# A change to a kernel

A Trainium2 kernel in Tile. Each change is traced through the code before it is run; then its result is given, and at the end why.

## The inputs

From the reference program:

~~~python
D_MODEL = 2048
BATCH = 1
SEQ = 512
DEPTH = 1
N_META = 16
CONV_W = D_MODEL // 2
N_CONV_GROUPS = 16
CONV_K = 3
RWKV_W = D_MODEL // 2
HEAD_N = 64
N_RWKV_HEADS = RWKV_W // HEAD_N
DECAY_LORA = 96
AAA_LORA = 96
GATE_LORA = 256
D_FF = 5632
FFN_K = 3
RMS_EPS = 1e-6
GN_EPS = 64e-5
DECAY_SCALE = math.exp(-0.5)
CONV_COLS = 3 * CONV_W
RWKV_COLS = 3 * RWKV_W + DECAY_LORA + AAA_LORA + GATE_LORA
IN_COLS = CONV_COLS + RWKV_COLS
kernel_name = "hymba_conv_rwkv7_hybrid_layer"
_drawn_inputs = setup_inputs
def setup_inputs(seed: int = 0) -> dict:
    key = jax.random.key(seed)
    ks = jax.random.split(key, 24)
    f32 = jnp.float32
    nrm = lambda k, shape, s: jax.random.normal(k, shape, f32) * s
    d = D_MODEL
    return {
        "x": nrm(ks[0], (BATCH, SEQ, d), 1.0),
        "meta_tokens": nrm(ks[1], (N_META, d), 1.0),
        "g_pre_mix": 1.0 + nrm(ks[2], (d,), 0.05),
        "w_in": nrm(ks[3], (d, IN_COLS), d ** -0.5),
        "conv_w": nrm(ks[4], (CONV_K, CONV_W), CONV_K ** -0.5),
        "mu_rwkv": jax.random.uniform(ks[5], (RWKV_COLS,), f32, 0.1, 0.9),
        "w_decay_up": nrm(ks[6], (DECAY_LORA, RWKV_W), 0.1 * DECAY_LORA ** -0.5),
        "w0": nrm(ks[7], (RWKV_W,), 0.5) - 0.5,
        "a_up": nrm(ks[8], (AAA_LORA, RWKV_W), 0.1 * AAA_LORA ** -0.5),
        "a0": nrm(ks[9], (RWKV_W,), 0.1),
        "g_up": nrm(ks[10], (GATE_LORA, RWKV_W), GATE_LORA ** -0.5),
        "k_k": 0.85 + nrm(ks[11], (RWKV_W,), 0.05),
        "k_a": 1.0 + nrm(ks[12], (RWKV_W,), 0.05),
        "r_k": nrm(ks[13], (N_RWKV_HEADS, HEAD_N), 0.1),
        "ln_x_w": 1.0 + nrm(ks[14], (RWKV_W,), 0.05),
        "ln_x_b": nrm(ks[15], (RWKV_W,), 0.02),
        "w_out": nrm(ks[16], (CONV_W + RWKV_W, d), (CONV_W + RWKV_W) ** -0.5),
        "g_post_mix": 1.0 + nrm(ks[17], (d,), 0.05),
        "g_pre_ffn": 1.0 + nrm(ks[18], (d,), 0.05),
        "w_gate_up": nrm(ks[19], (d, 2 * D_FF), d ** -0.5),
        "conv_ffn": nrm(ks[20], (FFN_K, D_FF), FFN_K ** -0.5),
        "w_down": nrm(ks[21], (D_FF, d), D_FF ** -0.5),
        "g_post_ffn": 1.0 + nrm(ks[22], (d,), 0.05),
    }
def setup_inputs(seed=0):
    import zlib
    import numpy as np
    out = dict(_drawn_inputs(seed))
    spreads = {}
    factors = {'w_decay_up': 8.0,
     'a_up': 3.415,
     'a0': 2.672,
     'k_k': 8.0,
     'ln_x_w': 3.116,
     'ln_x_b': 7.673}
    for name, (base, spread) in spreads.items():
        noise = np.random.default_rng([zlib.crc32(name.encode()), seed]).standard_normal(out[name].shape)
        drawn = base * np.exp(spread * noise) if base else spread * noise
        out[name] = __import__('jax').numpy.asarray(drawn.astype(out[name].dtype))
    for name, factor in factors.items():
        out[name] = (out[name] * factor).astype(out[name].dtype)
    return out
~~~

## The kernel

This version passes the check below.

~~~python
import math
import concourse.bass as bass
import concourse.tile as tile
from concourse import mybir
F32 = mybir.dt.float32
F32R = mybir.dt.float32r
AF = mybir.ActivationFunctionType
ALU = mybir.AluOpType
AX = mybir.AxisListType
PSUM = bass.MemoryType.PSUM
DRAM = bass.MemoryType.DRAM
D = 2048
SEQ = 512
META = 16
L = SEQ + META
KT = D // 128
CW = 1024
NP = 8
C = 32
NC = 17
LP = NC * C
T0 = META - 2
TY = L - T0
FF = 5632
NF = FF // 128
GF = 4
NG = NF // GF
EPS = 1e-6
GN_EPS = 64e-5
DS = math.exp(-0.5)
COLS = {}
NCOL = 0
for _n, _w in (("g_pre", KT), ("mu", 28), ("w0", NP), ("a0", NP), ("k_k", NP), ("k_a", NP), ("r_k", NP),
               ("lnw", NP), ("lnb", NP), ("conv_w", 3 * NP), ("g_post", KT), ("g_ffn", KT),
               ("conv_ffn", 3 * NF), ("g_post_ffn", KT)):
    COLS[_n] = NCOL
    NCOL += _w
T_WD, T_AD, T_GD, T_K, T_R, T_V, T_CC, T_CH, T_CB = 0, 1, 2, 4, 12, 20, 28, 36, 44
NT_IN = 52
KORD = (0, 1, 2, 3, 4, 5, 6, 8, 9, 10, 11, 12, 13, 14, 15, 7)
HP = 2000
D1, D2, D3 = 1.8, 1.92, 2.05
LAG, LATE, RELAX = 7, 6, 0
FP = ((0, 4, 8), (0, 2, 4, 8, 10))
RQ = 2
FP_ = 3
UV = 1
NS = 3.42
F3 = 0.8
PZ, MP = 512, 0
RB, WB = 3, 3
XB, N1, N2, N4, N5 = 12, 10, 5, 5, 20
PD1, PD2, PD3 = 4.19, 14.27, 1.82
ND, SD, ID, FC, LD, PO = 8.0, 19.28, 33.8, 0.68, 4.5, 7.0
def hymba(tc, I, out, ysp=None):
    nc = tc.nc
    V, S, G, PE, SP = nc.vector, nc.scalar, nc.gpsimd, nc.tensor, nc.sync
    from contextlib import ExitStack
    ctx = ExitStack()
    cp = ctx.enter_context(tc.tile_pool(name="cp", bufs=1))
    ap = ctx.enter_context(tc.tile_pool(name="ap", bufs=1))
    wp = ctx.enter_context(tc.tile_pool(name="wp", bufs=2))
    mp = ctx.enter_context(tc.tile_pool(name="mp", bufs=2, space=PSUM))
    dp = ctx.enter_context(tc.tile_pool(name="dp", bufs=1, space=DRAM))
    par = cp.tile([128, NCOL], F32, name="par")
    SP.dma_start(par, I["par"])
    cst = cp.tile([128, 256 + 64 + 32 + LP], F32, name="cst")
    z0 = cp.tile([128, 1], F32, name="z0")
    V.memset(z0, 0.0)
    S.activation(out=z0, in_=z0, func=AF.Copy, scale=1.0)
    ones = cst[:, 0:128]
    blk = cst[:, 128:256]
    gmask = cst[:, 256:320]
    amask = cst[:, 320:352]
    smask = cst[:, 352:352 + LP]
    omu = cp.tile([128, 28 + NP], F32, name="omu")
    V.tensor_scalar(out=omu[:, :28], in0=par[:, COLS["mu"]:COLS["mu"] + 28], scalar1=-1.0, scalar2=1.0,
                    op0=ALU.mult, op1=ALU.add)
    V.tensor_scalar(out=omu[:, 28:], in0=par[:, COLS["k_a"]:COLS["k_a"] + NP], scalar1=-1.0, scalar2=1.0,
                    op0=ALU.mult, op1=ALU.add)
    def pc(n, i):
        return par[:, COLS[n] + i:COLS[n] + i + 1]
    if ysp is None:
        ysp = dp.tile([KT, 128, TY], F32, name="ysp")
    def wload(src, into=None):
        raw = wp.tile([128, 512], F32, name="raw", bufs=RB)
        SP.dma_start(raw, src)
        hi, lo = into or (wp.tile([128, 512], F32R, name="whi", bufs=WB), wp.tile([128, 512], F32R, name="wlo", bufs=WB))
        S.copy(hi, raw)
        V.tensor_tensor(out=lo, in0=raw, in1=hi.bitcast(F32), op=ALU.subtract)
        return hi, lo
    def gemm(src, mov, spans, first=None, into=None, kept=None, parts=1):
        for ku in range(KT // 4):
            if kept is not None:
                hi, lo = kept[ku]
            else:
                hi, lo = wload(src[ku], into and into[ku]) if ku or first is None else first
            for k4 in range(4):
                k = ku * 4 + k4
                ws = slice(k4 * 128, k4 * 128 + 128)
                xh, xl = mov[k]
                for pi, (w, x) in enumerate(((hi, xh), (hi, xl), (lo, xh))):
                    for o, a, b in spans:
                        PE.matmul(o, w[:, ws], x[:, a:b], start=(k == 0 and pi == 0),
                                  stop=(k == KT - 1 and pi == 2))
                    if pi == 2 or parts == 3:
                        yield
    def run(g):
        for _ in g:
            pass
    def split(x, hi, lo, scale=None):
        if scale is None:
            S.copy(hi, x)
            V.tensor_tensor(out=lo, in0=x, in1=hi.bitcast(F32), op=ALU.subtract)
        else:
            S.activation(out=hi, in_=x, func=AF.Copy, scale=scale)
            V.scalar_tensor_tensor(out=lo, in0=x, scalar=scale, in1=hi.bitcast(F32), op0=ALU.mult, op1=ALU.subtract)
    def a_tiles(k, n):
        hi = ap.tile([128, L], F32R, name=f"ahi{k}")
        lo = ap.tile([128, L], F32R, name=f"alo{k}")
        return hi[:, :n], lo[:, :n]
    def rsqrt_guess(m, r, q):
        S.activation(out=r, in_=m, func=AF.Abs_reciprocal_sqrt)
        S.activation(out=q, in_=r, func=AF.Square)
        V.tensor_tensor(out=q, in0=m, in1=q, op=ALU.mult)
    def rms(ss, r, m, q, psp, tag, pb=2):
        n = r.shape[-1]
        ps = psp.tile([128, 512], F32, name="psn", tag=tag, bufs=pb)[:, :n]
        for i, x in enumerate(ss):
            PE.matmul(ps, ones, x, start=(i == 0), stop=(i == len(ss) - 1))
        V.tensor_scalar(out=m, in0=ps, scalar1=1.0 / D, scalar2=EPS, op0=ALU.mult, op1=ALU.add)
        rsqrt_guess(m, r, q)
        V.tensor_scalar(out=q, in0=q, scalar1=-0.5, scalar2=1.5, op0=ALU.mult, op1=ALU.add)
        V.tensor_tensor(out=r, in0=r, in1=q, op=ALU.mult)
    HL = ((0, 264), (264, 528))
    HY = ((0, 258), (258, TY))
    with tc.tile_pool(name="p1", bufs=1) as p1, tc.tile_pool(name="aux", bufs=2, space=PSUM) as aux, \
            tc.tile_pool(name="st", bufs=2, space=PSUM) as stp, tc.manual_schedule(engines={mybir.EngineType.PE}):
        SUV = []
        for i in range(3):
            t = p1.tile([128, 2, 2, 64], F32, name=f"SUV{i}")
            G.memset(t, 0.0)
            SUV.append(t)
        AT = p1.tile([128, 2, NC, C], F32, name="AT")
        xs = []
        ss = []
        for k in range(KT):
            xr = p1.tile([128, LP], F32, name="krv"[k % 3], bufs=2)[:, :L]
            SP.dma_start(xr, I["xT"][k])
            if k == 2:
                SP.dma_start(cst, I["cst"])
            if k == 0:
                first = wload(I["w_in"][0][0])
            hi, lo = a_tiles(k, L)
            split(xr, hi, lo, pc("g_pre", k))
            xs.append((hi, lo))
            sq = p1.tile([128, LP], F32, name=("sg", "al", "t1", "t2", "t3", "Pi")[k if k < 2 else 2 + k % 4])[:, :L]
            S.activation(out=sq, in_=xr, func=AF.Square)
            if k < 2:
                ss.append(sq)
            else:
                (G, V)[k % 2].tensor_tensor(out=ss[k % 2], in0=ss[k % 2], in1=sq, op=ALU.add)
        norm1 = []
        def inproj(t, halves, into=None):
            ps = mp.tile([128, 2, 512], F32, name="mps")
            yield from gemm(I["w_in"][t], xs, [(ps[:, i, :b - a], a, b) for i, (a, b) in enumerate(halves)],
                            first if t == 0 else None, into, None, 1 if t in (T_WD, T_AD) else FP_)
            return ps
        def evac(ps, t0, o, halves):
            rstd = norm1[0]
            if halves[0][1] - halves[0][0] == halves[1][1] - halves[1][0]:
                n = halves[0][1] - halves[0][0]
                a = halves[0][0]
                V.tensor_tensor(out=o[:, a - t0:a - t0 + 2 * n].rearrange("p (a b) -> p a b", a=2),
                                in0=ps[:, :, :n], in1=rstd[:, a:a + 2 * n].rearrange("p (a b) -> p a b", a=2),
                                op=ALU.mult)
            else:
                for i, (a, b) in enumerate(halves):
                    V.tensor_tensor(out=o[:, a - t0:b - t0], in0=ps[:, i, :b - a], in1=rstd[:, a:b], op=ALU.mult)
        def shift(ps, mi, o):
            z = p1.tile([128, L], F32, name="z", bufs=2)
            evac(ps, 0, z, HL)
            zm = p1.tile([128, L + 1], F32, name="zm")
            G.memset(zm[:, 0:1], 0.0)
            S.activation(out=zm[:, 1:], in_=z, func=AF.Copy, scale=pc("mu", mi))
            V.scalar_tensor_tensor(out=o, in0=z, scalar=omu[:, mi:mi + 1], in1=zm[:, :L], op0=ALU.mult, op1=ALU.add)
        def shifted(t, o):
            shift((yield from inproj(t, HL)), t, o)
        blkr = p1.tile([128, 128], F32R, name="blkr")
        V.tensor_copy(blkr, blk)
        def parts(x, hi, lo):
            split(x[:, :L], hi[:, :L], lo[:, :L])
            return hi, lo
        def blocksum(x):
            for a, b in HL:
                yield a, b, auxmm([(blkr, x[0]), (blkr, x[1])], a, b)
        def rtile(name):
            return p1.tile([128, LP], F32R, name=name)
        def auxmm(terms, a, b):
            ps = aux.tile([128, 512], F32, name="aux")
            for i, (w, x) in enumerate(terms):
                PE.matmul(ps[:, :b - a], w, x[:, a:b], start=(i == 0), stop=(i == len(terms) - 1))
            return ps[:, :b - a]
        xr_shape = [128, 2, 2, NC, 64]
        lox = []
        def lora_in(t):
            if t == T_WD:
                wad = p1.tile(xr_shape, F32R, name="XR", bufs=2).rearrange("p a b c d -> p (a b c d)")
                wd, ad = inproj(t, HL), inproj(T_AD, HL, [
                    (wad[:, 1024 * i:1024 * i + 512], wad[:, 1024 * i + 512:1024 * i + 1024]) for i in range(KT // 4)])
                for _ in range(KT):
                    next(wd)
                    yield
                    if _ >= LAG:
                        next(ad)
                        yield
                for _ in range(max(0, LAG - LATE)):
                    next(ad)
                    yield
                ps0 = yield from wd
                rstd = p1.tile([128, L], F32, name="rstd")
                m, q = p1.tile([128, LP], F32, name="t1"), p1.tile([128, LP], F32, name="t2")
                for a, b in HL:
                    rms([x[:, a:b] for x in ss], rstd[:, a:b], m[:, a:b], q[:, a:b], aux, "aux")
                norm1.append(rstd)
                both = p1.tile(xr_shape, F32R, name="XR", bufs=2).rearrange("p a b c d -> p (a b c d)")
                lox.extend([both[:, i * L:i * L + L] for i in (2 * n, 2 * n + 1)] for n in range(4))
                tb = p1.tile([128, 2 * C * C + C], F32, name="tb")
                o = tb[:, :L]
                shift(ps0, t, o)
                S.activation(out=o, in_=o, func=AF.Tanh)
                split(o, *lox[0])
                o = tb[:, L:2 * L]
                shift((yield from ad), T_AD, o)
                split(o, *lox[1])
            else:
                o = p1.tile([128, 2 * C * C + C], F32, name="tb")[:, :L]
                yield from shifted(t, o)
                S.activation(out=o, in_=o, func=AF.Sigmoid)
                split(o, *lox[2 + t - T_GD])
        lsp = [[dp.tile([128, L], F32, name=f"l{n}{P}") for n in range(4)] for P in range(NP)]
        def lora(P, n):
            m = 128 if n < 2 else 256
            i = (P + n) % 2
            w = p1.tile([128, 2, 9 - i, 64], F32R, name=f"BK{i}").rearrange("p a b c -> p (a b c)")
            raw, hi, lo = p1.tile([128, 256], F32, name="lr")[:, :m], w[:, :m], w[:, 512:512 + m]
            SP.dma_start(raw, I["lora"][P, :, 128 * n:128 * n + m])
            split(raw, hi, lo)
            terms = []
            for k in range(m // 128):
                x, ws = lox[n + k], slice(128 * k, 128 * k + 128)
                terms += [(hi[:, ws], x[0]), (hi[:, ws], x[1]), (lo[:, ws], x[0])]
            o = p1.tile([128, L], F32, name="lo")
            for a, b in HL:
                ps = auxmm(terms, a, b)
                if n < 2:
                    S.activation(out=o[:, a:b], in_=ps, func=AF.Sigmoid, bias=pc(("w0", "a0")[n], P))
                else:
                    S.copy(o[:, a:b], ps)
            SP.dma_start(lsp[P][n], o)
            yield (0.66 if n < 2 else 1.32), LD
        def chunked(x):
            return x.rearrange("p (c s) -> p c s", s=C)
        st = {}
        def rkv(P):
            for nm, T in (("k", T_K), ("r", T_R), ("v", T_V)):
                o = p1.tile([128, LP], F32, name=nm, bufs=2)
                G.memset(o[:, L:], 0.0)
                yield from shifted(T + P, o[:, :L])
                st[nm, P] = o
        def prep(P):
            s, p = P // 2, P % 2
            if p == 0:
                st["s", s] = (p1.tile([128, 2, 2, NC, 64], F32, name="XR", bufs=2),
                              p1.tile([128, 2, NC], F32, name="PC", bufs=2))
            XR, PC = st["s", s]
            k, r, v = st.pop(("k", P)), st.pop(("r", P)), st.pop(("v", P))
            sg = p1.tile([128, LP], F32, name="sg")
            G.memset(sg[:, L:], 0.0)
            SP.dma_start(sg[:, :L], lsp[P][0])
            al = p1.tile([128, LP], F32, name="al")
            G.memset(al[:, L:], 0.0)
            SP.dma_start(al[:, :L], lsp[P][1])
            cs = sg
            V.tensor_tensor_scan(out=cs, data0=smask, data1=sg, initial=0.0, op0=ALU.mult, op1=ALU.add)
            Pp = p1.tile([128, NC, C + 1], F32, name="PP")
            G.memset(Pp[:, :, 0:1], 1.0)
            S.activation(out=Pp[:, :, 1:], in_=chunked(cs), func=AF.Exp, scale=-DS)
            G.tensor_scalar(out=PC[:, p], in0=Pp[:, :, C], scalar1=1.0, scalar2=None, op0=ALU.mult)
            Pi = p1.tile([128, LP], F32, name="Pi")
            S.activation(out=Pi, in_=cs, func=AF.Exp, scale=DS)
            kk = p1.tile([128, LP], F32, name="kk")
            S.activation(out=kk, in_=k, func=AF.Copy, scale=pc("k_k", P))
            t1 = p1.tile([128, LP], F32, name="t1")
            S.activation(out=t1, in_=kk, func=AF.Square)
            bk = p1.tile([128, NC, 64], F32, name="bk")
            G.tensor_scalar(out=bk[:, :, C:], in0=chunked(al), scalar1=pc("k_a", P), scalar2=omu[:, 28 + P:29 + P],
                            op0=ALU.mult, op1=ALU.add)
            G.tensor_tensor(out=chunked(k), in0=chunked(k), in1=bk[:, :, C:], op=ALU.mult)
            x = parts(t1, rtile("t3"), rtile("t2"))
            yield 0, PD1
            t2 = p1.tile([128, LP], F32, name="t2")
            for a, b, ps in blocksum(x):
                V.tensor_scalar(out=t2[:, a:b], in0=ps, scalar1=1e-24, scalar2=None, op0=ALU.max)
            t3 = p1.tile([128, LP], F32, name="t3")
            rsqrt_guess(t2[:, :L], t3[:, :L], t1[:, :L])
            V.scalar_tensor_tensor(out=t3[:, :L], in0=kk[:, :L], scalar=-0.5, in1=t3[:, :L], op0=ALU.mult,
                                   op1=ALU.mult)
            V.scalar_tensor_tensor(out=kk[:, :L], in0=t1[:, :L], scalar=-3.0, in1=t3[:, :L], op0=ALU.add,
                                   op1=ALU.mult)
            G.tensor_tensor(out=al, in0=kk, in1=al, op=ALU.mult)
            for h in range(2):
                q = slice(64 * h, 64 * h + 64)
                V.scalar_tensor_tensor(out=XR[q, h, p, :, :C], in0=chunked(kk[q]), scalar=-1.0,
                                       in1=Pp[q, :, :C], op0=ALU.mult, op1=ALU.mult)
            for h in range(2):
                q = slice(64 * h, 64 * h + 64)
                G.tensor_tensor(out=XR[q, h, p, :, C:], in0=chunked(r[q]), in1=Pp[q, :, 1:], op=ALU.mult)
            V.tensor_tensor(out=bk[:, :, :C], in0=chunked(k), in1=chunked(Pi), op=ALU.mult)
            V.tensor_tensor(out=bk[:, :, C:], in0=chunked(al), in1=chunked(Pi), op=ALU.mult)
            br = p1.tile([128, LP], F32, name="t3")
            V.scalar_tensor_tensor(out=br[:, :L], in0=r[:, :L], scalar=pc("r_k", P), in1=k[:, :L], op0=ALU.mult, op1=ALU.mult)
            x = parts(br, rtile("t1"), rtile("t2"))
            yield 0.45, PD2
            for c0 in range(0, NC, 8):
                n = min(8, NC - c0)
                ps = aux.tile([128, 8, 64], F32, name="aux")
                for c in range(c0, c0 + n):
                    for h in range(2):
                        q = slice(64 * h, 64 * h + 64)
                        o = slice(64 - 64 * h, 128 - 64 * h)
                        PE.matmul(ps[o, c - c0], bk[q, c], XR[q, h, p, c], start=True, stop=True)
                for h in range(2):
                    o = slice(96 - 64 * h, 128 - 64 * h)
                    V.tensor_tensor(out=AT[32 - 32 * h:64 - 32 * h, p, c0:c0 + n], in0=ps[o, :n, :C],
                                    in1=amask[o].unsqueeze(1).to_broadcast([32, n, C]), op=ALU.mult)
                    o = slice(64 - 64 * h, 128 - 64 * h)
                    V.tensor_tensor(out=XR[o, h, p, c0:c0 + n], in0=ps[o, :n],
                                    in1=gmask[o].unsqueeze(1).to_broadcast([64, n, 64]), op=ALU.mult)
                yield 0.05 * n * 2, PD3
            for h in range(2):
                q = slice(64 * h, 64 * h + 64)
                G.tensor_tensor(out=XR[q, h, p, 1:], in0=XR[q, h, p, 1:],
                                in1=PC[q, p, :NC - 1].unsqueeze(2).to_broadcast([64, NC - 1, 64]), op=ALU.mult)
            b_ = br[:, :L]
            for a, b, ps in blocksum(x):
                V.tensor_tensor(out=b_[:, a:b], in0=ps, in1=v[:, a:b], op=ALU.mult)
            SP.dma_start(lsp[P][3], b_)
            bt = p1.tile([128, NC, 2, C], F32, name="bt", bufs=2)
            V.transpose(bt.rearrange("p c j s -> p (c j s)"), bk.rearrange("p c j -> p (c j)"))
            vt = p1.tile([128, LP], F32, name="vt", bufs=2)
            V.transpose(vt, v)
            st["m", P] = bt, vt
            yield 0.45, 0
        CH = ((0, 9), (9, NC))
        def moves(s, i):
            c0, c1 = CH[i]
            BK = p1.tile([128, 2, 9 - i, 64], F32, name=f"BK{i}")
            VT = p1.tile([128, 9 - i, 64], F32, name=f"VT{i}")
            for p in range(2):
                bt, vt = st["m", 2 * s + p]
                for q in range(4):
                    h, f = q // 2, (q % 2) * 32
                    r = slice(32 * q, 32 * q + 32)
                    for j in range(2):
                        o = 64 - 64 * h + 32 * j
                        S.copy(BK[o:o + 32, p, :c1 - c0, f:f + 32], bt[r, c0:c1, j])
                    o = 64 - 64 * h + 32 * p
                    S.copy(VT[o:o + 32, :c1 - c0, f:f + 32], chunked(vt[r])[:, c0:c1])
            d2 = st["d2", s]
            for h in range(2):
                for p in range(2):
                    q = (2 * h + p) * NC
                    SP.dma_start(AT[96 - 32 * h:128 - 32 * h, p, c0:c1], d2[q + c0:q + c1].rearrange("q s t -> s q t"))
            return BK, VT
        def ahead(s):
            st["f", s] = moves(s, 0)
            yield 0, SD
        def inverse(s):
            d1 = dp.tile([4 * NC, C, C], F32, name="d1", bufs=2)
            d2 = dp.tile([4 * NC, C, C], F32, name="d2", bufs=2)
            NQ = 4 * NC
            for h in range(2):
                SP.dma_start(d1[h * 2 * NC:(h + 1) * 2 * NC].rearrange("q s t -> s q t"),
                 AT[32 - 32 * h:64 - 32 * h].rearrange("s p c t -> s (p c) t"))
            H = C // 2
            tb = p1.tile([128, 2 * C * C + C], F32, name="tb")[:NQ]
            bb, tt = tb[:, :C * C + C], tb[:, C * C:]
            SP.dma_start(bb[:, :C * C], d1.rearrange("q s t -> q (s t)"))
            tm = p1.tile([128, 512], F32, name="tm")[:NQ]
            G.memset(tt[:, :C * C], 0.0)
            G.memset(tt[:, 0:C * C:C + 1], 1.0)
            def blocks(x):
                return x.rearrange("q (b e) -> q b e", b=2)[:, :, :H * C].rearrange("q b (s t) -> q b s t", s=H)[:, :, :, :H]
            def prod(o, a, b):
                nk, nj = b.shape[1], b.shape[2]
                ni = PZ // (nk * nj)
                for i in range(0, a.shape[1], ni):
                    m = tm[:, :PZ].rearrange("q (i j k) -> q i j k", i=ni, j=nj)
                    V.tensor_tensor(out=m, in0=b.rearrange("q k j -> q j k").unsqueeze(1).to_broadcast([NQ, ni, nj, nk]),
                                    in1=a[:, i:i + ni].unsqueeze(2).to_broadcast([NQ, ni, nj, nk]), op=ALU.mult)
                    V.tensor_reduce(out=o[:, i:i + ni], in_=m, axis=AX.X, op=ALU.add)
            bd, td = blocks(bb), blocks(tt)
            for j in range(H - 2, -1, -1):
                n = H - 1 - j
                m = tm[:, :2 * n * n].rearrange("q (b c j) -> q b c j", b=2, c=n)
                V.tensor_tensor(out=m, in0=td[:, :, j + 1:, j + 1:].rearrange("q b j c -> q b c j"),
                                in1=bd[:, :, j, j + 1:].unsqueeze(2).to_broadcast([NQ, 2, n, n]), op=ALU.mult)
                V.tensor_reduce(out=td[:, :, j, j + 1:], in_=m, axis=AX.X, op=ALU.add)
            bf = bb[:, :C * C].rearrange("q (s t) -> q s t", s=C)
            tf = tt[:, :C * C].rearrange("q (s t) -> q s t", s=C)
            Q = H // 2
            z = bf[:, H:, :H]
            prod(z[:, :, :Q], bf[:, :H, H:H + Q], tf[:, H:H + Q, H:H + Q])
            prod(z[:, :, Q:], bf[:, :H, H:], tf[:, H:, H + Q:])
            prod(tf[:, Q:H, H:], tf[:, Q:H, Q:H], z[:, Q:])
            prod(tf[:, :Q, H:], tf[:, :Q, :H], z)
            SP.dma_start(d2.rearrange("q s t -> q (s t)"), tt[:, :C * C])
            st["d2", s] = d2
            yield 0, ID
        def scan(s):
            XR, PC = st.pop(("s", s))
            BK, VT = zip(st.pop(("f", s)), moves(s, 1))
            yield 0, 0.5
            f = F3 if s == NP // 2 - 1 else 1
            yt = [p1.tile([128, L], F32, name="yt", bufs=4) for p in range(2)]
            for c in range(NC):
                cur, nxt = SUV[c % 3], SUV[(c + 1) % 3]
                for h in range(2):
                    o = 64 - 64 * h
                    for p in range(2):
                        G.tensor_scalar(out=cur[o:o + 32, h, p], in0=VT[c // 9][o + 32 * p:o + 32 * p + 32, c % 9], scalar1=1.0,
                                        scalar2=None, op0=ALU.mult)
                    if c == 0:
                        G.memset(cur[64 * h:64 * h + 64, h], 0.0)
                x0p = stp.tile([128, 2, 64], F32, name="st")
                for p in range(2):
                    for h in range(2):
                        PE.matmul(x0p[96 - 32 * h:128 - 32 * h, p], XR[:, h, p, c, :C], cur[:, h, p], start=True,
                                  stop=True)
                x0 = p1.tile([128, 2, 64], F32, name="x0", bufs=2)
                V.tensor_copy(x0[64:], x0p[64:])
                yield 0.2, D1 * f
                up = stp.tile([128, 2, 64], F32, name="st")
                for p in range(2):
                    for h in range(2):
                        i = slice(96 - 32 * h, 128 - 32 * h)
                        PE.matmul(up[96 - 64 * h:128 - 64 * h, p], AT[i, p, c], x0[i, p], start=True, stop=True)
                (V.tensor_copy if UV else S.copy)(cur[96:128, 0], up[96:128])
                V.tensor_copy(cur[32:64, 1], up[32:64])
                yield 0.2, D2 * f
                if c < NC - 1:
                    sp = stp.tile([128, 2, 64], F32, name="st")
                    for h in range(2):
                        q = slice(64 * h, 64 * h + 64)
                        o = slice(64 - 64 * h, 128 - 64 * h)
                        if c:
                            if not h:
                                s0 = p1.tile([128, 2, 64], F32, name="s0", bufs=2)
                            G.tensor_tensor(out=s0[q], in0=cur[q, h],
                                            in1=PC[q, :, c - 1].unsqueeze(2).to_broadcast([64, 2, 64]), op=ALU.mult)
                        for p in range(2):
                            PE.matmul(sp[q, p], BK[c // 9][o, p, c % 9], cur[o, h, p], start=True, stop=True)
                    for h in range(2):
                        q = slice(64 * h, 64 * h + 64)
                        if c:
                            V.tensor_tensor(out=nxt[q, h], in0=sp[q], in1=s0[q], op=ALU.add)
                        else:
                            V.tensor_copy(nxt[q, h], sp[q])
                yp = stp.tile([128, 2, C], F32, name="st")
                for p in range(2):
                    for h in range(2):
                        q = slice(64 * h, 64 * h + 64)
                        PE.matmul(yp[q, p], cur[:, h, p], XR[:, h, p, c, C:], start=True, stop=True)
                n = min(C, L - c * C)
                for p in range(2):
                    S.copy(yt[p][:, c * C:c * C + n], yp[:, p, :n])
                if c == CH[0][1] - 1:
                    st["half", s] = True
                yield 0.75, D3 * f
            for p in range(2):
                st["y", 2 * s + p] = yt[p]
        def norm(s):
            for p in range(2):
                yield from head_norm(2 * s + p, ("sg", "t1", "t2", "t3"))
        def head_norm(P, tags):
            def room(i, dtype=F32):
                return p1.tile([128, L if tags[i] == "lo" else LP], dtype, name=tags[i])
            ahead = P >= NP - 2
            if ahead:
                if P % 2:
                    t = p1.tile(xr_shape, F32, name="XR", bufs=2).rearrange("p a b c d -> p (a b c d)")
                else:
                    t = p1.tile([128, 2 * C * C + C], F32, name="tb")
                bv, g = t[:, :L], t[:, L:2 * L]
                SP.dma_start(bv, lsp[P][3])
                SP.dma_start(g, lsp[P][2])
            y = st.pop(("y", P))
            yc = room(0)[:, :L]
            x = parts(y, room(1, F32R), room(2, F32R))
            yield 0, NS
            for a, b, ps in blocksum(x):
                V.scalar_tensor_tensor(out=yc[:, a:b], in0=ps, scalar=-1.0 / 64, in1=y[:, a:b], op0=ALU.mult,
                                       op1=ALU.add)
            t1 = room(1)
            S.activation(out=t1[:, :L], in_=yc, func=AF.Square)
            x = parts(t1, room(3, F32R), room(2, F32R))
            yield 0.45, ND
            t2 = room(2)
            for a, b, ps in blocksum(x):
                V.tensor_scalar(out=t2[:, a:b], in0=ps, scalar1=1.0 / 64, scalar2=GN_EPS, op0=ALU.mult, op1=ALU.add)
            yield 0.45, ND
            t3 = room(3)
            rsqrt_guess(t2[:, :L], t3[:, :L], t1[:, :L])
            V.scalar_tensor_tensor(out=t3[:, :L], in0=yc, scalar=-0.5, in1=t3[:, :L], op0=ALU.mult, op1=ALU.mult)
            V.scalar_tensor_tensor(out=yc, in0=t1[:, :L], scalar=-3.0, in1=t3[:, :L], op0=ALU.add, op1=ALU.mult)
            if not ahead:
                bv = p1.tile([128, L], F32, name="lo")
                SP.dma_start(bv, lsp[P][3])
            V.scalar_tensor_tensor(out=yc, in0=yc, scalar=pc("lnw", P), in1=bv, op0=ALU.mult, op1=ALU.add)
            if not ahead:
                g = p1.tile([128, L], F32, name="lo")
                SP.dma_start(g, lsp[P][2])
                V.scalar_tensor_tensor(out=yc, in0=yc, scalar=pc("lnb", P), in1=g, op0=ALU.add, op1=ALU.mult)
                SP.dma_start(ysp[NP + P], yc[:, T0:])
            else:
                o = p1.tile([128, LP], F32, name="k", bufs=2)[:, T0:L]
                V.scalar_tensor_tensor(out=o, in0=yc[:, T0:], scalar=pc("lnb", P), in1=g[:, T0:], op0=ALU.add,
                                       op1=ALU.mult)
                ylast[NP + P] = o
        ylast = {}
        HC = ((T0 - 2, T0 - 2 + 258), (T0 + 256, L))
        def conv(j):
            zc = p1.tile([128, TY + 2], F32, name="zm")
            evac((yield from inproj(T_CC + j, HC)), T0 - 2, zc, HC)
            zh = p1.tile([128, TY + 2], F32, name="z", bufs=2)
            evac((yield from inproj(T_CH + j, HC)), T0 - 2, zh, HC)
            G.tensor_tensor(out=zc, in0=zc, in1=zh, op=ALU.mult)
            HB = ((T0, T0 + 258), (T0 + 258, L))
            ps = yield from inproj(T_CB + j, HB)
            u = p1.tile([128, TY], F32, name="lo")
            S.activation(out=u, in_=zc[:, 0:TY], func=AF.Copy, scale=pc("conv_w", j))
            for i in (1, 2):
                V.scalar_tensor_tensor(out=u, in0=zc[:, i:i + TY], scalar=pc("conv_w", i * NP + j), in1=u,
                                       op0=ALU.mult, op1=ALU.add)
            zb = p1.tile([128, TY], F32, name="z", bufs=2)
            evac(ps, T0, zb, HB)
            G.tensor_tensor(out=u, in0=u, in1=zb, op=ALU.mult)
            if j < NP - 1:
                SP.dma_start(ysp[j], u)
            else:
                ylast[j] = u
        done = {}
        lora_at = 0.0
        tasks = []
        def task(name, gen, after, rank):
            tasks.append([rank, name, gen, after, 0.0])
        loras = [("lora", i, n) for i in range(NP) for n in range(3)]
        for P in range(NP):
            s, p = P // 2, P % 2
            for n in range(3):
                task(("lora", P, n), lora(P, n), ([("lorain", 0)] if n < 2 else [("lorain", 2), ("lorain", 3)]), 3 + P / 10 + 2 * (n == 2))
            task(("prep", P), prep(P), [("rkv", P), ("lora", P, 0), ("lora", P, 1)] + ([("prep", P - 1)] if P else [])
                 + (([("begun", "inv", s - 1)] + loras * (P == 2) if RELAX else [("inv", s - 1)] + loras * (P == 2)) if s else []) + ([("scan", s - 2)] if s > 1 else [])
                 + ([("begun", "scan", s - 1)] if s and p else []), 1)
            if p:
                task(("inv", s), inverse(s), [("prep", P)], 0)
                task(("ahead", s), ahead(s), [("inv", s)] + (loras if s == 0 else [("half", s - 1)]), 0)
                task(("scan", s), scan(s), [("ahead", s)] + ([("scan", s - 1)] + ([("norm", s - 2)] if s > 1 else []) if s else []), 0)
                if s < NP // 2 - 1:
                    task(("norm", s), norm(s), [("scan", s)], 2)
                else:
                    task(("last", 0), head_norm(P - 1, ("sg", "t1", "t2", "t3")), [("scan", s)], 2)
                    task(("last", 1), head_norm(P, ("al", "kk", "Pi", "lo")), [("scan", s)], 2)
        rq = [(("rkv", P), rkv(P), [("prep", P - 2)] if P > 1 else []) for P in range(NP)]
        lq = [(("lorain", t), lora_in(t), []) for t in (0, 2, 3)]
        rq = lq[:1] + rq[:RQ] + lq[1:] + rq[RQ:]
        cq = [(("conv", j), conv(j), []) for j in range(NP)]
        fills = [rq, cq]
        now = 0.0
        cur = None
        held = None
        while tasks or any(fills) or cur:
            ready = [t for t in tasks if all(a in done for a in t[3])]
            for t in ready:
                t[4] = max([t[4]] + [done[a] for a in t[3]] + [lora_at] * (t[1][0] == "lora"))
            go = [t for t in ready if t[4] <= now and (t[1][0] not in ("prep", "norm") or held in (None, t[1]))]
            if go:
                t = min(go, key=lambda t: t[0])
                new = ("begun",) + t[1] not in done
                done[("begun",) + t[1]] = now
                if t[1][0] in ("prep", "norm"):
                    held = t[1]
                try:
                    with tc.high_priority(offset=MP if new and t[1][0] in ("ahead", "scan") else HP):
                        cost, delay = next(t[2])
                    if t[1][0] == "scan" and ("half", t[1][1]) in st:
                        done["half", t[1][1]] = now
                    now += cost
                    t[4] = now + delay
                    if t[1][0] == "lora":
                        lora_at = t[4]
                except StopIteration:
                    tasks.remove(t)
                    done[t[1]] = now
                    if held == t[1]:
                        held = None
                continue
            if cur is None:
                for q in fills:
                    if q and all(a in done for a in q[0][2]):
                        cur = q.pop(0)
                        break
            if cur is None:
                now = max(now + 0.1, min(t[4] for t in ready))
                continue
            try:
                next(cur[1])
                now += FC if cur[0][0] == "lorain" and cur[0][1] == 0 else FC / FP_
            except StopIteration:
                done[cur[0]] = now + PO
                cur = None
        ys = []
        for i, k in enumerate(KORD):
            if k in ylast:
                yr = ylast[k]
            else:
                yr = p1.tile([128, LP], F32, name="rv"[i % 2], bufs=2)[:, :TY]
                SP.dma_start(yr, ysp[k])
            hi, lo = a_tiles(i, TY)
            split(yr, hi, lo)
            ys.append((hi, lo))
    with tc.tile_pool(name="p2", bufs=2) as p2, tc.tile_pool(name="ps2", bufs=1, space=PSUM) as ps2:
        h = p2.tile([128, KT, TY], F32, name="h", bufs=1)
        def squares(ss, x, m):
            n = x.shape[-1]
            sq = ss if m == 0 else p2.tile([128, TY], F32, name="sq")[:, :n]
            S.activation(out=sq, in_=x, func=AF.Square)
            if 0 < m < KT - 1:
                G.tensor_tensor(out=ss, in0=ss, in1=sq, op=ALU.add)
            return sq
        def halves(name):
            return [p2.tile([128, b - a], F32, name=f"{name}{i}", bufs=1) for i, (a, b) in enumerate(HY)]
        def rms2(ss, r, tag="d"):
            n = r.shape[-1]
            m, q = (p2.tile([128, TY], F32, name="ta")[:, :n] for _ in range(2))
            rms(ss, r, m, q, ps2, tag)
        ss, r1, ss2, r2 = halves("ss"), halves("ra"), halves("sb"), halves("rb")
        hs = [a_tiles(m, TY) for m in range(KT)]
        sq = [None, None]
        def mixed(ps, m, i):
            a, b = HY[i]
            sq[i] = squares(ss[i], ps[i][:, :b - a], m)
            S.activation(out=h[:, m, a:b], in_=ps[i][:, :b - a], func=AF.Copy, scale=pc("g_post", m))
        def residual(i):
            a, b = HY[i]
            for m in range(KT):
                xr = p2.tile([128, 264], F32, name="xr", bufs=XB)[:, :b - a]
                SP.dma_start(xr, I["xT"][m, :, T0 + a:T0 + b])
                hm = p2.tile([128, 264], F32, name="xr", bufs=XB)[:, :b - a]
                V.tensor_tensor(out=hm, in0=h[:, m, a:b], in1=r1[i], op=ALU.mult)
                G.tensor_tensor(out=h[:, m, a:b], in0=hm, in1=xr, op=ALU.add)
                split(h[:, m, a:b], hs[m][0][:, a:b], hs[m][1][:, a:b], pc("g_ffn", m))
                yield
        def half(ps, i):
            a, b = HY[i]
            return [(ps[i][:, :b - a], a, b)]
        def ups():
            t = mp.tile([128, 2, 512], F32, name="mps")
            return [t[:, i] for i in range(2)], ps2.tile([128, 512], F32, name="u", bufs=2)
        def kept_weights():
            return [(p2.tile([128, SEQ], F32R, name="hhi", bufs=8), p2.tile([128, SEQ], F32R, name="hlo", bufs=8))
                    for _ in range(KT // 4)]
        def products(f, ps, pu):
            yield from gemm(I["w_gate"][f], hs, [half(ps, i)[0] for i in range(2)])
            yield from gemm(I["w_up"][f], hs, [(pu, 2, TY)])
        for m in range(KT - 3):
            t = mp.tile([128, 2, 512], F32, name="mps")
            ps = [t[:, i] for i in range(2)]
            run(gemm(I["w_out"][m], ys, [half(ps, i)[0] for i in range(2)]))
            for i in range(2):
                mixed(ps, m, i)
        acc = p2.tile([128, KT, SEQ], F32R, name="acc", bufs=1)
        with tc.manual_schedule(engines={mybir.EngineType.PE}):
            last = []
            for m in range(KT - 3, KT):
                if m == KT - 3:
                    keep = kept_weights()
                    ps = [ps2.tile([128, 512], F32, name="u", bufs=2) for _ in range(2)]
                else:
                    keep = [tuple(acc[:, ((m - KT + 2) * 4 + ku) * 2 + j] for j in range(2)) for ku in range(KT // 4)]
                    t = mp.tile([128, 2, 512], F32, name="mps")
                    ps = [t[:, i] for i in range(2)]
                run(gemm(I["w_out"][m], ys, half(ps, 0), into=keep))
                mixed(ps, m, 0)
                last.append((ps, keep))
            n = 0
            res = iter(())
            for m, (ps, keep) in zip(range(KT - 3, KT), last):
                for _ in gemm(None, ys, half(ps, 1), kept=keep):
                    n += 1
                    if n == N1:
                        rms2([ss[0], sq[0]], r1[0])
                        res = residual(0)
                    if n % 2 == 0:
                        next(res, None)
                mixed(ps, m, 1)
            run(res)
            f0 = ups()
            keep = [kept_weights() for _ in range(2)]
            res = iter(())
            for i, ((a, b), (c, d)) in enumerate(zip(HY, ((2, 258), (258, TY)))):
                gg = gemm(I["w_gate"][0], hs, half(f0[0], i), **{("into", "kept")[i]: keep[0]})
                gu = gemm(I["w_up"][0], hs, [(f0[1][:, c - 2:d - 2], c, d)], **{("into", "kept")[i]: keep[1]})
                for n, _ in enumerate(zip(gg, gu)):
                    if i == 0 and n == N2:
                        rms2([ss[1], sq[1]], r1[1])
                        res = residual(1)
                    next(res, None)
                run(gu)
                run(res)
            f1 = ups()
            for n, _ in enumerate(products(1, *f1)):
                for i, (a, b) in enumerate(HY):
                    if n < KT:
                        sq[i] = squares(ss2[i], h[:, n, a:b], n)
                    if n == N5:
                        rms2([ss2[i], sq[i]], r2[i])
        hid = {}
        def gateup(f):
            ps, pu = f0 if f == 0 else f1 if f == 1 else ups()
            if f > 1:
                run(products(f, ps, pu))
            zg = p2.tile([128, TY], F32, name="ta")
            for i, (a, b) in enumerate(HY):
                V.tensor_tensor(out=zg[:, a:b], in0=ps[i][:, :b - a], in1=r2[i], op=ALU.mult)
            u = p2.tile([128, SEQ], F32, name="sq")
            S.activation(out=u, in_=zg[:, 0:SEQ], func=AF.Copy, scale=pc("conv_ffn", f))
            for i in (1, 2):
                V.scalar_tensor_tensor(out=u, in0=zg[:, i:i + SEQ], scalar=pc("conv_ffn", i * NF + f), in1=u,
                                       op0=ALU.mult, op1=ALU.add)
            S.activation(out=u, in_=u, func=AF.Silu)
            for i, (a, b) in enumerate(((2, 258), (258, TY))):
                G.tensor_tensor(out=u[:, a - 2:b - 2], in0=u[:, a - 2:b - 2], in1=r2[i][:, 2 - 2 * i:], op=ALU.mult)
            V.tensor_tensor(out=u, in0=u, in1=pu, op=ALU.mult)
            hi = p2.tile([128, SEQ], F32R, name="hhi", bufs=8)
            lo = p2.tile([128, SEQ], F32R, name="hlo", bufs=8)
            split(u, hi, lo)
            hid[f] = (hi, lo)
        acc = p2.tile([128, KT, SEQ], F32, name="acc", bufs=1)
        def down(g, a, b, after, keep=None, kept=None):
            for m in range(KT):
                hi, lo = kept[m] if kept else wload(I["w_down"][g, m], keep and keep[m])
                pd = ps2.tile([128, 512], F32, name="u" if b - a < SEQ and m % 2 else "d", bufs=2)[:, :b - a]
                for i in range(GF):
                    xh, xl = hid[g * GF + i]
                    ws = slice(i * 128, i * 128 + 128)
                    for pi, (w, x) in enumerate(((hi, xh), (hi, xl), (lo, xh))):
                        PE.matmul(pd, w[:, ws], x[:, a:b], start=(i == 0 and pi == 0), stop=(i == GF - 1 and pi == 2))
                if g == 0:
                    S.copy(acc[:, m, a:b], pd)
                else:
                    V.tensor_tensor(out=acc[:, m, a:b], in0=acc[:, m, a:b], in1=pd, op=ALU.add)
                after(m)
        for g in range(NG):
            for i in range(GF):
                gateup(g * GF + i)
            if g:
                down(g - 1, 0, SEQ, lambda m: None)
        HS = SEQ // 2
        keep = [a_tiles(m, SEQ) for m in range(KT)]
        ss3, r3 = halves("ss"), halves("ra")
        def square(i):
            a, b = i * HS, i * HS + HS
            def f(m):
                if i == 0 and m == 2:
                    V.tensor_scalar(out=z0, in0=acc[:, 0, 0:1], scalar1=0.0, scalar2=1.0, op0=ALU.mult, op1=ALU.add)
                    S.activation(out=z0, in_=z0, func=AF.Abs_reciprocal_sqrt)
                sq[i] = squares(ss3[i][:, :HS], acc[:, m, a:b], m)
                S.activation(out=acc[:, m, a:b], in_=acc[:, m, a:b], func=AF.Copy, scale=pc("g_post_ffn", m))
            return f
        def finish(i, m, n):
            a, b = i * HS, i * HS + HS
            o = acc[:, m:m + n, a:b]
            V.tensor_tensor(out=o, in0=o, in1=r3[i][:, :HS].unsqueeze(1).to_broadcast([128, n, HS]), op=ALU.mult)
            e = G if m in FP[i] else V
            e.tensor_tensor(out=o, in0=o, in1=h[:, m:m + n, 2 + a:2 + b], op=ALU.add)
        def store(i, m, n):
            a, b = i * HS, i * HS + HS
            SP.dma_start(out[m:m + n, :, a:b].rearrange("m p t -> p m t"), acc[:, m:m + n, a:b])
        with tc.manual_schedule(engines={mybir.EngineType.PE}):
            down(NG - 1, 0, HS, square(0), keep=keep)
        with tc.manual_schedule(engines={mybir.EngineType.PE, mybir.EngineType.DVE}):
            second = square(1)
            def after(m):
                second(m)
                if m == N4:
                    rms2([ss3[0][:, :HS], sq[0]], r3[0][:, :HS], "u")
                if N4 < m <= N4 + 8:
                    finish(0, 2 * (m - N4 - 1), 2)
                    if (m - N4) % 2 == 0:
                        store(0, 2 * (m - N4 - 2), 4)
            down(NG - 1, HS, SEQ, after, kept=keep)
            rms2([ss3[1][:, :HS], sq[1]], r3[1][:, :HS], "u")
            for m in range(0, KT, 2):
                finish(1, m, 2)
                store(1, m, 2)
    ctx.close()
def layout(np, inp):
    A = {k: np.asarray(v) for k, v in inp.items()}
    r = {}
    x = np.concatenate([A["meta_tokens"], A["x"][0]], axis=0)
    r["xT"] = x.T.reshape(KT, 128, L)
    def tiles(w):
        k, n = w.shape
        return w.reshape(k // 512, 4, 128, n // 128, 128).transpose(3, 0, 2, 1, 4).reshape(n // 128, k // 512, 128, 512)
    w = A["w_in"]
    o = 3 * CW
    def pad(a, n):
        return np.concatenate([a, np.zeros(a.shape[:-1] + (n - a.shape[-1],), a.dtype)], axis=-1)
    o3 = o + 3 * CW
    cols = [pad(w[:, o3:o3 + 96], 128), pad(w[:, o3 + 96:o3 + 192], 128), w[:, o3 + 192:o3 + 448],
            w[:, o + CW:o + 2 * CW], w[:, o:o + CW], w[:, o + 2 * CW:o + 3 * CW],
            w[:, CW:2 * CW], w[:, 2 * CW:3 * CW], w[:, :CW]]
    r["w_in"] = tiles(np.concatenate(cols, axis=1))
    r["w_out"] = tiles(A["w_out"].reshape(KT, 128, D)[list(KORD)].reshape(D, D))
    r["w_gate"] = tiles(A["w_gate_up"][:, :FF])
    r["w_up"] = tiles(A["w_gate_up"][:, FF:])
    r["w_down"] = A["w_down"].reshape(NG, GF, 128, KT, 128).transpose(0, 3, 2, 1, 4).reshape(NG, KT, 128, 512)
    def up(w):
        w = w.reshape(-1, NP, 128).transpose(1, 0, 2)
        return np.concatenate([w, np.zeros((NP, 128 - w.shape[1], 128), w.dtype)], axis=1)
    gup = A["g_up"].reshape(2, 128, NP, 128).transpose(2, 1, 0, 3).reshape(NP, 128, 256)
    r["lora"] = np.concatenate([up(A["w_decay_up"]), up(A["a_up"]), gup], axis=2)
    def col(v):
        return v.reshape(-1, 128).T
    mu = A["mu_rwkv"]
    mo = 3 * CW
    mus = [pad(mu[mo:mo + 96], 128), pad(mu[mo + 96:mo + 192], 128), mu[mo + 192:],
           mu[CW:2 * CW], mu[:CW], mu[2 * CW:3 * CW]]
    r["par"] = np.concatenate([col(v) for v in (
        A["g_pre_mix"], np.concatenate(mus), A["w0"], A["a0"], A["k_k"], A["k_a"], A["r_k"].reshape(-1), A["ln_x_w"],
        A["ln_x_b"], A["conv_w"].reshape(-1), A["g_post_mix"], A["g_pre_ffn"], A["conv_ffn"].reshape(-1),
        A["g_post_ffn"])], axis=1)
    f = np.float32
    pi = np.arange(128)[:, None]
    s = pi % 32
    t = np.arange(32)[None, :]
    isk = (pi // 32) % 2 == 0
    gm = np.concatenate([((s < t) & isk), s <= t], axis=1)
    am = s < t
    blk = (pi // 64) == (np.arange(128)[None, :] // 64)
    sm = np.broadcast_to((np.arange(LP) % C != 0)[None, :], (128, LP))
    r["cst"] = np.concatenate([np.ones((128, 128)), blk, gm, am, sm], axis=1).astype(f)
    return {k: np.ascontiguousarray(v) for k, v in r.items()}
def kernel(**inputs):
    import numpy as np
    import concourse.bacc as bacc
    from concourse.bass_utils import run_bass_kernel_spmd
    arrays = layout(np, inputs)
    nc = bacc.Bacc("TRN2", target_bir_lowering=False, num_devices=1, dynamic_dma_scratch_size=1024)
    I = {k: nc.dram_tensor(k + "_dram", v.shape, mybir.dt.from_np(v.dtype), kind="ExternalInput").ap()
         for k, v in arrays.items()}
    out = nc.dram_tensor("out_dram", (KT, 128, SEQ), F32, kind="ExternalOutput").ap()
    with tile.TileContext(nc, schedule_with_timeline_sim=True) as tc:
        hymba(tc, I, out)
    r = run_bass_kernel_spmd(nc, [{k + "_dram": v for k, v in arrays.items()}], core_ids=[0])
    got = np.asarray(r.results[0]["out_dram"])
    return np.ascontiguousarray(got.reshape(D, SEQ).T)[None]
~~~

## The check

Each version is built for the chip and then run in the instruction-level simulator with its race detector on. The run must end, and the outputs must be finite and agree with the reference within bounds. A version can fail by a data race, a semaphore race, a deadlock, NaN or inf, wrong values, a read of memory that it has not written, or a refusal by the build. The simulator fills memory that was never written with NaN and refuses most reads of bytes that still belong to an earlier tile. Tile gives a tile its slot at its first write; tiles of one tag take their slots in the order in which the code first writes them, while other ready work may be reordered; a deadlock over slots is found when the kernel is built.

## Change 1, to the kernel above

~~~diff
--- before.py
+++ after.py
@@ -28,6 +28,8 @@
 EPS = 1e-6
 GN_EPS = 64e-5
 DS = math.exp(-0.5)
+def mark(n):
+    pass
 COLS = {}
 NCOL = 0
 for _n, _w in (("g_pre", KT), ("mu", 28), ("w0", NP), ("a0", NP), ("k_k", NP), ("k_a", NP), ("r_k", NP),
@@ -45,7 +47,7 @@
 RQ = 2
 FP_ = 3
 UV = 1
-NS = 3.42
+NS, NSE, NDE = 3.42, 5.0, 10.0
 F3 = 0.8
 PZ, MP = 512, 0
 RB, WB = 3, 3
@@ -63,7 +65,7 @@
     mp = ctx.enter_context(tc.tile_pool(name="mp", bufs=2, space=PSUM))
     dp = ctx.enter_context(tc.tile_pool(name="dp", bufs=1, space=DRAM))
     par = cp.tile([128, NCOL], F32, name="par")
-    SP.dma_start(par, I["par"])
+    SP.dma_start(par[:, :KT], I["par"][:, :KT])
     cst = cp.tile([128, 256 + 64 + 32 + LP], F32, name="cst")
     z0 = cp.tile([128, 1], F32, name="z0")
     V.memset(z0, 0.0)
@@ -74,10 +76,6 @@
     amask = cst[:, 320:352]
     smask = cst[:, 352:352 + LP]
     omu = cp.tile([128, 28 + NP], F32, name="omu")
-    V.tensor_scalar(out=omu[:, :28], in0=par[:, COLS["mu"]:COLS["mu"] + 28], scalar1=-1.0, scalar2=1.0,
-                    op0=ALU.mult, op1=ALU.add)
-    V.tensor_scalar(out=omu[:, 28:], in0=par[:, COLS["k_a"]:COLS["k_a"] + NP], scalar1=-1.0, scalar2=1.0,
-                    op0=ALU.mult, op1=ALU.add)
     def pc(n, i):
         return par[:, COLS[n] + i:COLS[n] + i + 1]
     if ysp is None:
@@ -147,6 +145,12 @@
         for k in range(KT):
             xr = p1.tile([128, LP], F32, name="krv"[k % 3], bufs=2)[:, :L]
             SP.dma_start(xr, I["xT"][k])
+            if k == 1:
+                SP.dma_start(par[:, KT:], I["par"][:, KT:])
+                V.tensor_scalar(out=omu[:, :28], in0=par[:, COLS["mu"]:COLS["mu"] + 28], scalar1=-1.0, scalar2=1.0,
+                                op0=ALU.mult, op1=ALU.add)
+                V.tensor_scalar(out=omu[:, 28:], in0=par[:, COLS["k_a"]:COLS["k_a"] + NP], scalar1=-1.0, scalar2=1.0,
+                                op0=ALU.mult, op1=ALU.add)
             if k == 2:
                 SP.dma_start(cst, I["cst"])
             if k == 0:
@@ -498,7 +502,7 @@
             y = st.pop(("y", P))
             yc = room(0)[:, :L]
             x = parts(y, room(1, F32R), room(2, F32R))
-            yield 0, NS
+            yield 0, NS if ahead else NSE
             for a, b, ps in blocksum(x):
                 V.scalar_tensor_tensor(out=yc[:, a:b], in0=ps, scalar=-1.0 / 64, in1=y[:, a:b], op0=ALU.mult,
                                        op1=ALU.add)
@@ -509,7 +513,7 @@
             t2 = room(2)
             for a, b, ps in blocksum(x):
                 V.tensor_scalar(out=t2[:, a:b], in0=ps, scalar1=1.0 / 64, scalar2=GN_EPS, op0=ALU.mult, op1=ALU.add)
-            yield 0.45, ND
+            yield 0.45, ND if ahead else NDE
             t3 = room(3)
             rsqrt_guess(t2[:, :L], t3[:, :L], t1[:, :L])
             V.scalar_tensor_tensor(out=t3[:, :L], in0=yc, scalar=-0.5, in1=t3[:, :L], op0=ALU.mult, op1=ALU.mult)
@@ -587,6 +591,7 @@
             go = [t for t in ready if t[4] <= now and (t[1][0] not in ("prep", "norm") or held in (None, t[1]))]
             if go:
                 t = min(go, key=lambda t: t[0])
+                mark("%s%d" % t[1][:2])
                 new = ("begun",) + t[1] not in done
                 done[("begun",) + t[1]] = now
                 if t[1][0] in ("prep", "norm"):
@@ -614,12 +619,14 @@
             if cur is None:
                 now = max(now + 0.1, min(t[4] for t in ready))
                 continue
+            mark("%s%s" % (cur[0] + ("",))[:2])
             try:
                 next(cur[1])
                 now += FC if cur[0][0] == "lorain" and cur[0][1] == 0 else FC / FP_
             except StopIteration:
                 done[cur[0]] = now + PO
                 cur = None
+        mark("out")
         ys = []
         for i, k in enumerate(KORD):
             if k in ylast:
@@ -706,6 +713,7 @@
                         next(res, None)
                 mixed(ps, m, 1)
             run(res)
+            mark('ffn')
             f0 = ups()
             keep = [kept_weights() for _ in range(2)]
             res = iter(())
@@ -767,6 +775,7 @@
                 gateup(g * GF + i)
             if g:
                 down(g - 1, 0, SEQ, lambda m: None)
+        mark('fin')
         HS = SEQ // 2
         keep = [a_tiles(m, SEQ) for m in range(KT)]
         ss3, r3 = halves("ss"), halves("ra")
~~~

### Trace

1. Hunks in order.
- `def mark(n): pass`: a Python function that emits nothing.
- `NS, NSE, NDE = 3.42, 5.0, 10.0`: model delays only.
- First `par` DMA: cut to columns 0..15 of the `par` tile (pool `cp`, bufs 1).
- The two `omu` writes are removed near the top.
- The loop over `k` gets, at k == 1, a DMA of `par[:, KT:]` and the two `omu` writes.
- `head_norm`: the first yield becomes `NS if ahead else NSE`, the third `ND if ahead else NDE`. The emission order around tags `sg`, `t1`, `t2`, `t3`, `lo`, `yt` can move.
- Five `mark` calls: `mark("%s%d" % t[1][:2])`, `mark("%s%s" % (cur[0] + ("",))[:2])`, `"out"`, `'ffn'`, `'fin'`.

2. Format strings. Could one raise in Python? Task names are `("lora", P, n)`, `("prep", P)`, `("inv", s)`, `("ahead", s)`, `("scan", s)`, `("norm", s)`, `("last", 0)`, `("last", 1)`. The subscript binds before `%`, and `[:2]` gives a string and an int each time. For fills, `("rkv", 0) + ("",)` cut to two is `("rkv", 0)`. `mark` is a module-level name that nothing shadows. Closed.

3. Coverage of `par`. `COLS["g_pre"]` is 0 with width KT = 16, and `mu` starts at 16. The first DMA writes [0, 16), the second [16, NCOL). Together they cover the tile, and source and destination slices match in shape. Both keep the 128 partitions in dim 0. The first has 64-byte runs, which the Trainium skill calls slow below 512 B but not wrong.

4. Who reads `par` before the second DMA? Trip k = 0: `split(xr, hi, lo, pc("g_pre", 0))` reads column 0, written by the first DMA. `wload` reads no `par`. Trip k = 1: the second DMA is traced before `pc("g_pre", 1)`, which reads column 1 from the first DMA. Trip k = 15 reads column 15, the last one of the first DMA. Apart from the two `omu` writes at k == 1, traced directly behind the second DMA, the first read of a column at or above 16 is in `shift` through `pc("mu", mi)`, traced after the loop; `conv_w`, `w0` and the others come later still. Could a scheduler hoist one above the DMA? Each overlaps bytes the DMA writes, so it has a RAW edge and a wait for the full completion count. Closed.

5. The second DMA against ACT and DVE reads of columns 0..15. The bytes are disjoint, so there is no race whatever the order. If the tracking were per tile, the DMA would wait only for the k = 0 readers, which need the first DMA, `xr` and the `ahi0` and `alo0` slots. None of them needs column 16 or above, so no cycle forms.

6. `omu`. The two writes cover [0, 28) and [28, 36), reading `par` at `mu` and `k_a`, both inside the second DMA. Readers are `shift` (`omu[:, mi:mi + 1]`) and `prep` (`omu[:, 28 + P:29 + P]`), both after the loop. The operands are fp32 SBUF on VectorE with immediate scalars, as before. A same-engine read of a just-written scalar needs a wait (the Trainium skill's VectorE page on the DRAIN), and Tile derives it from the traced write. Its slot is in `cp`, bufs 1, a single tile of its tag. Taking it while `p1` is open is not special: `cst` belongs to the same pool and is first written by the DMA at k == 2. Neighbours on VectorE are the `split` subtracts of k = 0 and k = 1; if `omu` is placed between them it waits for a DMA already issued, which waits on no DVE work of that later position. Closed.

7. Now the delays. `norm(s)` runs two heads, neither `ahead` since P is at most 5. One head now costs 5 + 0.45 + 8 + 0.45 + 10 by the code, if the second yield stays at `ND`. The diff context decides: the altered yield is the one after `t2`; the yield after `parts(t1, ...)` keeps `ND` = 8. So a head takes 23.9 model units and a norm about 48, against about 41 before.

8. Does a longer norm overlap something on `sg`, `t1`, `t2`, `t3`? `prep` uses these, but `held in (None, t[1])` excludes a prep while a norm is open and the reverse, however long. `lora_in` uses `t1`, `t2` only in the `lorain 0` fill, before any prep. `("last", 0)` uses all four and is not covered by `held`; it waits only for `("scan", 3)`. Suspicion: could norm 2 still be open when last 0 starts? Then last 0's `sg` would wait for norm 2's `yc`, read after a later PE blocksum, while the PE order is fixed: a cycle.

9. Test. Scan 3 depends on `("scan", 2)`, `("norm", 1)` and `("ahead", 3)`, the last needing inv 3 and so prep 7. Hence when scan 3 starts, every prep and norm 1 are finished, `held` is free, and norm 2 is ready. Scan 3 lasts 17 × (1.8 + 1.92 + 2.05) × 0.8 = 78.5 of delays plus 17 × 1.15 = 19.6 of costs, about 98. Norm 2 has rank 2, but scan 3's delays of at least 1.44 leave it a place between segments: before a fill is taken, `go` is examined again. Norm 2 gains at most a few units in waits over its 48. It ends dozens of units before last 0. The suspicion closes with the margin of step 9's two sums.

10. `yt`, bufs 4. Scans 0 and 1 take four; scan 2 needs the pair of scan 0, and `[("norm", s - 2)]` makes it follow norm 0 in the emission; scan 3 follows norm 1 the same way. A longer norm delays the scan, it does not break the order. Can the loop lock itself? Norm depends on its scan only, and a begun norm always advances; a blocked prep resumes after it. `now = max(now + 0.1, ...)` keeps time moving. No cycle.

11. Tag `lo`, bufs 1. Norm's `bv` and `g` are both taken in its final segment with no yield between their write and read. Lora's `o` and conv's `u` are also used within one segment, except `ylast[7] = u`. If conv 7 now came before norm 2's final segment, `bv` would wait for `u`'s reader, the `split` at i = 15. That split writes `ahi15` and `alo15`, whose old readers are input-projection matmuls, ending with conv 7, all earlier on PE; ACT and DVE are not manual there, so it can be placed early. No dependence returns to `bv`. Last 1 takes `lo` under the same dependence. Closed.

12. Fills. `rkv(P)` waits for prep P − 2, so tags `k`, `r`, `v` with bufs 2 keep their order whatever the delays. `z`, `zm` belong to fills alone, one `cur` at a time. `aux` tiles of PSUM are consumed within their segment. Lora's `BK0`, `BK1` stay before ahead 0 by the `loras` dependency. `tb`: inverse takes it in one segment; last 0 takes it only after scan 3.

13. Weighing. No arithmetic of the values changes, no buffer grows, and `mark` emits nothing. The riskiest new access is the `omu` and `mu` read against the late `par` DMA, closed by its being traced at k == 1, before every read at or above column 16. The second risk is the new norm length, closed by 48 against 98 units and by `held`. What remains is an unforeseen slot cycle from a shifted emission order. The forecast is a pass.

Verdict before the run: it passes the check (chance of passing: 92 in 100).

### Result

The version passed the check.

## Why change 1 passed

A near version read memory that it had not written, or went out of bounds:

~~~text
RuntimeError: Attempt to read data for sbuf tensor par_69 (id: 6) accessed memory that's uninitialized
~~~

From that version to this one:

~~~diff
--- before.py
+++ after.py
@@ -77,8 +77,4 @@
     smask = cst[:, 352:352 + LP]
     omu = cp.tile([128, 28 + NP], F32, name="omu")
-    V.tensor_scalar(out=omu[:, :28], in0=par[:, COLS["mu"]:COLS["mu"] + 28], scalar1=-1.0, scalar2=1.0,
-                    op0=ALU.mult, op1=ALU.add)
-    V.tensor_scalar(out=omu[:, 28:], in0=par[:, COLS["k_a"]:COLS["k_a"] + NP], scalar1=-1.0, scalar2=1.0,
-                    op0=ALU.mult, op1=ALU.add)
     def pc(n, i):
         return par[:, COLS[n] + i:COLS[n] + i + 1]
@@ -152,4 +148,8 @@
             if k == 1:
                 SP.dma_start(par[:, KT:], I["par"][:, KT:])
+                V.tensor_scalar(out=omu[:, :28], in0=par[:, COLS["mu"]:COLS["mu"] + 28], scalar1=-1.0, scalar2=1.0,
+                                op0=ALU.mult, op1=ALU.add)
+                V.tensor_scalar(out=omu[:, 28:], in0=par[:, COLS["k_a"]:COLS["k_a"] + NP], scalar1=-1.0, scalar2=1.0,
+                                op0=ALU.mult, op1=ALU.add)
             if k == 2:
                 SP.dma_start(cst, I["cst"])
~~~

`omu` needs columns 16 and above of `par`: `mu` starts at column 16, and `k_a` lies further on. The change cuts the first load to `par[:, :KT]`, columns 0 to 15. The easiest break was therefore any read of a later column traced before the second load.

Here `SP.dma_start(par[:, KT:], I["par"][:, KT:])` comes at k == 1 with both `omu` writes directly behind it. Tile orders a read after a write it has already traced, so both wait for the data. Until then only `pc("g_pre", k)` reads `par`, inside columns 0 to 15. `shift`, `lora` and `prep` are traced after the loop.

The near version had the same split load but left both `omu` writes above the loop, where no traced write covered their columns. No dependence on the later DMA could arise. The simulator stopped with a read of uninitialized memory in `par_69`; the message names the tensor but not the reader. Likely it was the first `omu` write, reading `mu`. In the kernel before the change, the full `SP.dma_start(par, I["par"])` protected these lines.

The deciding rule, that a read gets its read-after-write dependence only on an earlier traced write, comes from Tile's documented access tracking; the message agrees.

The new delays move emission order only. The `held` test keeps prep and norm apart, and norm 2 (about 48 units) fits within scan 3 (about 98).

On a chip. No chip run of this version is shown, and a pass in the simulator leaves that open.

The trace in hindsight. The forecast was right. Step 6 decided it: `omu` is written after the second load has been traced. Step 4 closed the other reads of column 16 and above.

One detail of step 9 is false: it gives scan 3's delays as at least 1.44, but the first yield of `scan` is `yield 0, 0.5`, which `f` does not scale. The other delays are at least 1.44, and the comparison of 48 with 98 units does not rest on that one. 

Recounted: 64-byte runs in the first load; one head 5 + 0.45 + 8 + 0.45 + 10 = 23.9, a norm 47.8 against 40.64 before; scan 3 78.47 + 19.55, about 98.

Step 9 rests on an estimate of how the emission loop interleaves, and step 11 on an assumed order of conv 7. The pass settles that this emission order builds with no slot cycle and gives no reported race in the simulator. Other values of `NSE` and `NDE` were not run.

To carry over. When one load is split and part of it is moved later in the code, list every read of the late part and check that each is traced after the new load, setup arithmetic that derives constants included.
